# Attention stage tail and the start of the merge: earlier score products, spatial-gating product and its rounding moved into the last stage, and the third gate projected in the score banks

A Trainium2 kernel in raw Bass, reviewed for correctness before it was run.

## The reference

~~~python
import jax
import jax.numpy as jnp
from jax import lax
import numpy as np
D_MODEL = 1024
BATCH = 1
SEQ = 512
DEPTH = 2
DEC_BATCH = 1
DEC_SEQ = 64
PAST_LEN = 1024
CHUNK = 64
HEAD_DIM = 64
A_HEADS = 4
A_WIDTH = A_HEADS * HEAD_DIM
A_BAND_CHUNKS = 8
A_WINDOW = A_BAND_CHUNKS * CHUNK
REL_MAX = 128
REL_SIZE = REL_MAX + CHUNK
B_HEADS = 8
B_WIDTH = B_HEADS * HEAD_DIM
Q_BLOCK = 128
C_GROUPS = 4
C_GROUP_W = 64
C_WIDTH = C_GROUPS * C_GROUP_W
C_CHUNK = 128
N_BRANCH = 3
P_TOTAL = 3 * A_WIDTH + 3 * B_WIDTH + B_HEADS + 2 * C_WIDTH + N_BRANCH * D_MODEL
D_FF = 2752
FFN_RES = 0.5
N_MOD = 9
RMS_EPS = 1e-6
NEG_INF = -1e30
FORGET_BIAS_INIT = 3.0
kernel_name = "hybrid_streaming_encoder_step"
def rmsnorm(x, g):
    xf = x.astype(jnp.float32)
    y = xf * lax.rsqrt(jnp.mean(xf * xf, axis=-1, keepdims=True) + RMS_EPS)
    return (y * g.astype(jnp.float32)).astype(x.dtype)
def adaln(c, w_ada, b_ada):
    return jnp.split(jax.nn.silu(c) @ w_ada + b_ada, N_MOD, axis=-1)
def pre_mod(h, g_pre, shift, scale):
    return rmsnorm(h, g_pre) * (1 + scale[:, None, :]) + shift[:, None, :]
def post_add(h, y, g_post, gate, weight):
    return h + weight * gate[:, None, :] * rmsnorm(y, g_post)
def swiglu(x, w1, w2):
    g, u = jnp.split(x @ w1, 2, axis=-1)
    return (jax.nn.silu(g) * u) @ w2
def in_proj_split(x, w_in, b_forget, c_vnorm_g):
    B, T, _ = x.shape
    sizes = [A_WIDTH] * 3 + [B_WIDTH] * 3 + [B_HEADS] + [C_WIDTH] * 2
    cuts = [int(i) for i in np.cumsum(sizes)]
    qa, ka, va, qb, kb, vb, fb, uc, vc, gl = jnp.split(x @ w_in, cuts, axis=-1)
    def heads(t, h):
        return t.reshape(B, T, h, HEAD_DIM)
    logf = jax.nn.log_sigmoid(fb.astype(jnp.float32) + b_forget.astype(jnp.float32))
    vc = rmsnorm(vc, c_vnorm_g)
    return (heads(qa, A_HEADS), heads(ka, A_HEADS), heads(va, A_HEADS),
            heads(qb, B_HEADS), heads(kb, B_HEADS), heads(vb, B_HEADS), logf, uc, vc, gl)
def band_attention(q, k, v, q_pos, k_pos, rel_bias):
    s = jnp.einsum('bqhd,bkhd->bhqk', q, k).astype(jnp.float32) * (HEAD_DIM ** -0.5)
    rel = jnp.clip(q_pos[:, None] - k_pos[None, :], -(CHUNK - 1), REL_MAX) + (CHUNK - 1)
    s = s + rel_bias.astype(jnp.float32)[:, rel][None]
    qc = q_pos[:, None] // CHUNK
    kc = k_pos[None, :] // CHUNK
    mask = (kc <= qc) & (kc >= qc - A_BAND_CHUNKS) & (k_pos[None, :] >= 0)
    s = jnp.where(mask[None, None], s, NEG_INF)
    p = jax.nn.softmax(s, axis=-1).astype(v.dtype)
    return jnp.einsum('bhqk,bkhd->bqhd', p, v)
def band_attention_prompt(q, k, v, rel_bias):
    B, T = q.shape[:2]
    pad = ((0, 0), (A_WINDOW, 0), (0, 0), (0, 0))
    kp = jnp.pad(k, pad)
    vp = jnp.pad(v, pad)
    band = A_WINDOW + CHUNK
    def one_chunk(c):
        start = c * CHUNK
        qc = lax.dynamic_slice_in_dim(q, start, CHUNK, axis=1)
        kc = lax.dynamic_slice_in_dim(kp, start, band, axis=1)
        vc = lax.dynamic_slice_in_dim(vp, start, band, axis=1)
        q_pos = start + jnp.arange(CHUNK)
        k_pos = start - A_WINDOW + jnp.arange(band)
        return band_attention(qc, kc, vc, q_pos, k_pos, rel_bias)
    out = lax.map(one_chunk, jnp.arange(T // CHUNK))
    return jnp.moveaxis(out, 0, 1).reshape(B, T, A_HEADS, HEAD_DIM)
def fox_block(q, k, v, f_q, f_k, q_pos, k_pos):
    s = jnp.einsum('bqhd,bkhd->bhqk', q, k).astype(jnp.float32) * (HEAD_DIM ** -0.5)
    s = s + jnp.swapaxes(f_q, 1, 2)[..., :, None] - jnp.swapaxes(f_k, 1, 2)[..., None, :]
    mask = k_pos[None, :] <= q_pos[:, None]
    s = jnp.where(mask[None, None], s, NEG_INF)
    p = jax.nn.softmax(s, axis=-1).astype(v.dtype)
    return jnp.einsum('bhqk,bkhd->bqhd', p, v)
def fox_prompt(q, k, v, logf):
    B, T = q.shape[:2]
    F = jnp.cumsum(logf, axis=1)
    pos = jnp.arange(T)
    def one_block(i):
        start = i * Q_BLOCK
        qb = lax.dynamic_slice_in_dim(q, start, Q_BLOCK, axis=1)
        fq = lax.dynamic_slice_in_dim(F, start, Q_BLOCK, axis=1)
        return fox_block(qb, k, v, fq, F, start + jnp.arange(Q_BLOCK), pos)
    out = lax.map(one_block, jnp.arange(T // Q_BLOCK))
    return jnp.moveaxis(out, 0, 1).reshape(B, T, B_HEADS, HEAD_DIM)
def spatial_gating(u, v, w_s, b_s):
    B, T, _ = u.shape
    L = min(T, C_CHUNK)
    tri = jnp.tril(jnp.ones((L, L), w_s.dtype))
    wm = w_s[:, :L, :L] * tri
    vr = v.reshape(B, T // L, L, C_GROUPS, C_GROUP_W)
    mixed = jnp.einsum('gij,bnjgc->bnigc', wm, vr) + jnp.swapaxes(b_s[:, :L], 0, 1)[None, None, :, :, None]
    return u * mixed.reshape(B, T, C_WIDTH)
def merge_branches(oa, ob, oc, gl, b_gate, w_br_a, w_br_b, w_br_c, w_out):
    B, T = oa.shape[:2]
    ga, gb, gc = jnp.split(jax.nn.sigmoid(gl + b_gate), N_BRANCH, axis=-1)
    m = (ga * (oa.reshape(B, T, A_WIDTH) @ w_br_a)
         + gb * (ob.reshape(B, T, B_WIDTH) @ w_br_b)
         + gc * (oc @ w_br_c))
    return m @ w_out
def mixer_prompt(x, w_in, b_forget, a_rel_bias, c_vnorm_g, c_spatial_w, c_spatial_b,
                 b_gate, w_br_a, w_br_b, w_br_c, w_out):
    T = x.shape[1]
    qa, ka, va, qb, kb, vb, logf, uc, vc, gl = in_proj_split(x, w_in, b_forget, c_vnorm_g)
    oa = band_attention_prompt(qa, ka, va, a_rel_bias)
    ob = fox_prompt(qb, kb, vb, logf)
    oc = spatial_gating(uc, vc, c_spatial_w, c_spatial_b)
    y = merge_branches(oa, ob, oc, gl, b_gate, w_br_a, w_br_b, w_br_c, w_out)
    rows = min(A_WINDOW, T)
    return y, (ka[:, T - rows:], va[:, T - rows:], kb, vb, logf)
def mixer_sample(x, a_k, a_v, b_k, b_v, b_logf, w_in, b_forget, a_rel_bias, c_vnorm_g,
                 c_spatial_w, c_spatial_b, b_gate, w_br_a, w_br_b, w_br_c, w_out):
    Tn = x.shape[1]
    past = b_k.shape[1]
    rows = a_k.shape[1]
    qa, ka, va, qb, kb, vb, logf, uc, vc, gl = in_proj_split(x, w_in, b_forget, c_vnorm_g)
    q_pos = past + jnp.arange(Tn)
    ka_all = jnp.concatenate([a_k, ka], axis=1)
    va_all = jnp.concatenate([a_v, va], axis=1)
    oa = band_attention(qa, ka_all, va_all, q_pos, past - rows + jnp.arange(rows + Tn), a_rel_bias)
    kb_all = jnp.concatenate([b_k, kb], axis=1)
    vb_all = jnp.concatenate([b_v, vb], axis=1)
    F = jnp.cumsum(jnp.concatenate([b_logf.astype(jnp.float32), logf], axis=1), axis=1)
    ob = fox_block(qb, kb_all, vb_all, F[:, past:], F, q_pos, jnp.arange(past + Tn))
    oc = spatial_gating(uc, vc, c_spatial_w, c_spatial_b)
    y = merge_branches(oa, ob, oc, gl, b_gate, w_br_a, w_br_b, w_br_c, w_out)
    return y, (ka_all[:, Tn:], va_all[:, Tn:], kb, vb, logf, vc)
def setup_inputs(seed: int = 0) -> dict:
    key = jax.random.key(seed)
    ks = jax.random.split(key, 26)
    def nrm(k, shape, s=1.0):
        return jax.random.normal(k, shape, jnp.float32) * s
    a_rows = min(A_WINDOW, PAST_LEN)
    return {
        "x_prompt": nrm(ks[0], (BATCH, SEQ, D_MODEL)),
        "x_sample": nrm(ks[1], (DEC_BATCH, DEC_SEQ, D_MODEL)),
        "c_prompt": nrm(ks[2], (BATCH, D_MODEL)),
        "c_sample": nrm(ks[3], (DEC_BATCH, D_MODEL)),
        "cache_a_k": nrm(ks[4], (DEPTH, DEC_BATCH, a_rows, A_HEADS, HEAD_DIM)),
        "cache_a_v": nrm(ks[5], (DEPTH, DEC_BATCH, a_rows, A_HEADS, HEAD_DIM)),
        "cache_b_k": nrm(ks[6], (DEPTH, DEC_BATCH, PAST_LEN, B_HEADS, HEAD_DIM)),
        "cache_b_v": nrm(ks[7], (DEPTH, DEC_BATCH, PAST_LEN, B_HEADS, HEAD_DIM)),
        "cache_b_logf": jax.nn.log_sigmoid(FORGET_BIAS_INIT + nrm(ks[8], (DEPTH, DEC_BATCH, PAST_LEN, B_HEADS))),
        "w_ada": nrm(ks[9], (DEPTH, D_MODEL, N_MOD * D_MODEL), 0.5 * D_MODEL ** -0.5),
        "b_ada": nrm(ks[10], (DEPTH, N_MOD * D_MODEL), 0.02),
        "norm_g": 1.0 + nrm(ks[11], (DEPTH, 6, D_MODEL), 0.01),
        "ffn_w1": nrm(ks[12], (DEPTH, 2, D_MODEL, 2 * D_FF), D_MODEL ** -0.5),
        "ffn_w2": nrm(ks[13], (DEPTH, 2, D_FF, D_MODEL), D_FF ** -0.5),
        "w_in": nrm(ks[14], (DEPTH, D_MODEL, P_TOTAL), D_MODEL ** -0.5),
        "b_forget": FORGET_BIAS_INIT + nrm(ks[15], (DEPTH, B_HEADS), 0.1),
        "b_gate": nrm(ks[16], (DEPTH, N_BRANCH * D_MODEL), 0.02),
        "a_rel_bias": nrm(ks[17], (DEPTH, A_HEADS, REL_SIZE), 0.5),
        "c_vnorm_g": 1.0 + nrm(ks[18], (DEPTH, C_WIDTH), 0.01),
        "c_spatial_w": nrm(ks[19], (DEPTH, C_GROUPS, C_CHUNK, C_CHUNK), C_CHUNK ** -0.5),
        "c_spatial_b": 1.0 + nrm(ks[20], (DEPTH, C_GROUPS, C_CHUNK), 0.1),
        "w_br_a": nrm(ks[21], (DEPTH, A_WIDTH, D_MODEL), A_WIDTH ** -0.5),
        "w_br_b": nrm(ks[22], (DEPTH, B_WIDTH, D_MODEL), B_WIDTH ** -0.5),
        "w_br_c": nrm(ks[23], (DEPTH, C_WIDTH, D_MODEL), C_WIDTH ** -0.5),
        "w_out": nrm(ks[24], (DEPTH, D_MODEL, D_MODEL), D_MODEL ** -0.5),
    }
def reference(x_prompt, x_sample, c_prompt, c_sample, cache_a_k, cache_a_v, cache_b_k, cache_b_v,
              cache_b_logf, w_ada, b_ada, norm_g, ffn_w1, ffn_w2, w_in, b_forget, b_gate, a_rel_bias,
              c_vnorm_g, c_spatial_w, c_spatial_b, w_br_a, w_br_b, w_br_c, w_out):
    hp, hs = x_prompt, x_sample
    sp = [[] for _ in range(5)]
    ss = [[] for _ in range(6)]
    for l in range(DEPTH):
        mp = adaln(c_prompt, w_ada[l], b_ada[l])
        ms = adaln(c_sample, w_ada[l], b_ada[l])
        g = norm_g[l]
        mw = (w_in[l], b_forget[l], a_rel_bias[l], c_vnorm_g[l], c_spatial_w[l], c_spatial_b[l],
              b_gate[l], w_br_a[l], w_br_b[l], w_br_c[l], w_out[l])
        hp = post_add(hp, swiglu(pre_mod(hp, g[0], mp[0], mp[1]), ffn_w1[l, 0], ffn_w2[l, 0]), g[1], mp[2], FFN_RES)
        hs = post_add(hs, swiglu(pre_mod(hs, g[0], ms[0], ms[1]), ffn_w1[l, 0], ffn_w2[l, 0]), g[1], ms[2], FFN_RES)
        yp, st_p = mixer_prompt(pre_mod(hp, g[2], mp[3], mp[4]), *mw)
        hp = post_add(hp, yp, g[3], mp[5], 1.0)
        ys, st_s = mixer_sample(pre_mod(hs, g[2], ms[3], ms[4]), cache_a_k[l], cache_a_v[l], cache_b_k[l],
                                cache_b_v[l], cache_b_logf[l], *mw)
        hs = post_add(hs, ys, g[3], ms[5], 1.0)
        hp = post_add(hp, swiglu(pre_mod(hp, g[4], mp[6], mp[7]), ffn_w1[l, 1], ffn_w2[l, 1]), g[5], mp[8], FFN_RES)
        hs = post_add(hs, swiglu(pre_mod(hs, g[4], ms[6], ms[7]), ffn_w1[l, 1], ffn_w2[l, 1]), g[5], ms[8], FFN_RES)
        for lst, st in zip(sp, st_p):
            lst.append(st)
        for lst, st in zip(ss, st_s):
            lst.append(st)
    new_a_k_prompt, new_a_v_prompt, new_b_k_prompt, new_b_v_prompt, new_b_logf_prompt = [jnp.stack(s, 0) for s in sp]
    new_a_k_sample, new_a_v_sample, new_b_k_sample, new_b_v_sample, new_b_logf_sample, new_c_v_sample = [jnp.stack(s, 0) for s in ss]
    return (hp, hs, new_a_k_prompt, new_a_v_prompt, new_b_k_prompt, new_b_v_prompt, new_b_logf_prompt,
            new_a_k_sample, new_a_v_sample, new_b_k_sample, new_b_v_sample, new_b_logf_sample, new_c_v_sample)
_drawn_inputs = setup_inputs
def setup_inputs(seed=0):
    import zlib
    import numpy as np
    out = dict(_drawn_inputs(seed))
    spreads = {}
    factors = {'cache_b_logf': 46.388,
     'norm_g': 5.156,
     'b_gate': 8.0,
     'a_rel_bias': 3.011,
     'c_vnorm_g': 22.884,
     'cache_b_v': 3.444,
     'b_forget': 4.128}
    for name, (base, spread) in spreads.items():
        noise = np.random.default_rng([zlib.crc32(name.encode()), seed]).standard_normal(out[name].shape)
        drawn = base * np.exp(spread * noise) if base else spread * noise
        out[name] = jnp.asarray(drawn.astype(out[name].dtype))
    for name, factor in factors.items():
        out[name] = (out[name] * factor).astype(out[name].dtype)
    return out
~~~

## The kernel before

This version passed the check below.

Parts that the change does not touch are left out, as marked.

~~~python
import numpy as np
import concourse.bass as bass
from concourse import mybir
F32 = mybir.dt.float32
F32R = mybir.dt.float32r
ACT = mybir.ActivationFunctionType
ALU = mybir.AluOpType
AXX = mybir.AxisListType.X
P = 128
D_MODEL = 1024
SEQ = 512
DEC = 64
TOK = SEQ + DEC
HALF = TOK // 2
DEPTH = 2
PAST = 1024
A_WIN = 512
HD = 64
A_HEADS, B_HEADS = 4, 8
CHUNK = 64
REL_MAX = 128
C_GROUPS = 4
D_FF = 2752
KD = D_MODEL // P
KF = -(-D_FF // P)
N_MOD = 9
N_ADA = N_MOD * KD
NT = 5
EPS = 1e-6
NEG = -1e30
FAR = 3e38
A_PAIRS, B_PAIRS = A_HEADS // 2, B_HEADS // 2
NP = A_PAIRS + B_PAIRS
UNITS = 10
TWINS = UNITS // 2
SEGS_A, SEGS_B = 12, 14
NSEG = B_PAIRS * SEGS_B + A_PAIRS * SEGS_A
PROBS = 3
STRIP = 640
EST, VAR, R1 = range(3)
SHIFT, TOTAL_P, INVERSE = range(3)
NCONST, NMASK = 2, 3
IDENT, ONES = range(NCONST)
TRI_GT, CAUSAL, TRI_LE = range(NMASK)
SH = 2
XW = 608
ALIGN = 128
GAP = 512
TRI = 3 * KD
CHUNK_TILES = KD
CHUNK_COLS = CHUNK_TILES * P
SLOTS = 5
F1_CHUNKS = 2 * KF - 1
TAIL = D_FF - (KF - 1) * P
assert 2 * TAIL == P
CHUNKS = [("f1a", F1_CHUNKS), ("f2a", KF), ("tri", 3 * (NP + 1)), ("uc", 2), ("gate", 4 * KD), ("out", KD),
          ("f1b", F1_CHUNKS), ("f2b", KF)]
GROUPS = [("f1a", KF - 1, KF - 1), ("f2a", KD // 2, KD // 2), ("tri", 2 * NP + 1, NP + 1), ("uc", 1, 1),
          ("gate", 3 * KD, 3 * KD), ("out", 4, 3), ("f1b", KF - 1, KF - 1), ("f2b", KD // 2, KD // 2)]
N_MODS = DEPTH * N_MOD
FIRST_MODS = (1, 0)
RING_FROM = 2 * KD
ADA_PART = {(0, "a"): (16, 64), (0, "b"): (64, 96), (1, "a"): (96, 144), (1, "b"): (144, 144)}
ADA_COLS = 256
# ... lines 65 to 71 left out
GROUP_AT, GROUP_N = running(GROUPS)
TOTAL = DEPTH * CHUNK_N
def chunk(l, ph, i):
    return l * CHUNK_N + CHUNK_AT[ph][0] + i
F1_SLOTS = KF - 2
# ... lines 77 to 84 left out
BOTH = (0, 1)
F2_PIECES = [(o, BOTH) for o in range(KD - 1)] + [(KD - 1, (0,)), (KD - 1, (1,))]
BANDS = 4
BAND = P // BANDS
LATE_SUMS = {1: (0, BANDS), 5: (1, 0), 7: (1, BANDS)}
BANDS_AT = 2
TURN_F_AT, TURN_V_AT = KD + 1, KD + 4
SQUARES = ({3: (0, 1, 2, 3), 5: (4, 5), 7: (6, 7)}, {1: (0, 1), 3: (2, 3), 5: (4, 5), 7: (6, 7)})
OUT_HALVED = (KD - 3, KD - 2, KD - 1)
OUT_PIECES = [(o, BOTH) for o in range(KD - 3)] + [(o, (b,)) for b in BOTH for o in OUT_HALVED]
PIECES = (F2_PIECES, OUT_PIECES, F2_PIECES)
PIECE_AT = (0, len(F2_PIECES), len(F2_PIECES) + len(OUT_PIECES))
N_PIECES = sum(len(x) for x in PIECES)
HALVES_AT = (0, 1, 1 + len(OUT_HALVED))
N_HALVES = 2 + len(OUT_HALVED)
MIX_AT = SLOTS - 1
TAIL_AT = SLOTS - 2
H_GROUPS = ((0, 1), (1, 2), (2, 4), (4, 6), (6, 8))
OUT_H = ((0, 4), (4, 6), (6, 8))
# ... lines 104 to 112 left out
def columns(b):
    return slice(b * HALF, (b + 1) * HALF)
def moving(b):
    return columns(0) if b == 0 else slice(HALF, TOK + SH)
def spans(halves):
# ... lines 118 to 123 left out
class Signal:
    def __init__(self, nc, name, per_layer, slots=0, step=1):
        self.sem = nc.alloc_semaphore(name)
# ... lines 127 to 131 left out
UNIT = [(hh, i) for i in (0, 4, 3, 2, 1) for hh in (0, 1)]
SAMPLE = 1
LEAD = 11
STAGE_ENDS = (35, 59, 83, 107, 130, (NP - 1) * TRI + 4 * KD)
HEAD_WORK = (1, 1, 2, 2, 1, 2, 1, 1)
WORK = HEAD_WORK + (1, 1, 1, 1) * (TWINS - 1)
HEAD_UNITS = (0, 0, 0, 0, 1, 1, 1, 2)
# ... lines 139 to 169 left out
def build_program(nc, ins, outs):
# ... lines 171 to 233 left out
    SC = PAST + DEC
# ... lines 235 to 266 left out
    ps = nc.alloc_psum_tensor("ps", [P, 8, 512], F32)
    pair = [ps[:, 2 * p:2 * p + 2, 0:HALF] for p in range(4)]
    sum_y = [ps[:, bank, 0:HALF] for bank in (4, 7)]
    def shifted(p):
        return ps[:, 2 * p + 1, HALF:HALF + SH]
    ada_ps = ps[:, 6, 0:ADA_COLS]
# ... lines 273 to 281 left out
    scratch = nc.dram_tensor("f_scratch", (DEPTH, B_HEADS, SEQ + SC), F32, kind="Internal").ap()
    def two(ap):
        return ap.rearrange("p (b n) -> p b n", b=2)
    S = lambda *a, **k: Signal(nc, *a, **k)
# ... lines 286 to 398 left out
    def _(sp):
# ... lines 400 to 412 left out
        def mixer_inputs(l):
# ... lines 414 to 418 left out
            sp.dma_start(mask[:, :, :], ins["mask"]).then_inc(mix_in.sem, 16)
            sp.dma_start(b_gate[:, :, :].rearrange("p a b -> p (a b)"), row_of("b_gate", l)).then_inc(mix_in.sem, 16)
            sp.dma_start(cache_k[:, :], row_of("ck_b", l * B_PAIRS)).then_inc(first_ck_in.sem, 16)
            sp.dma_start(cache_v[:, :, :].rearrange("p t n -> p (t n)"), row_of("cv_b", l * B_PAIRS)
                         ).then_inc(first_cv_in.sem, 16)
        def load(l, ph, i, src, index):
            c = chunk(l, ph, i)
            if c >= SLOTS:
                sp.wait_ge(chunk_done.sem, chunk_done.done(0, c - SLOTS))
            sp.dma_start(w_in[:, c % SLOTS, :], src[index:index + 1, :, :].rearrange("a p n -> p (a n)")
                         ).then_inc(raw_full[c % SLOTS].sem, 16)
# ... lines 430 to 466 left out
    def _(pe):
        credits(pe, [prob_turned, o_summed])
        mm, turn_in = nc.tensor.matmul, nc.tensor.transpose
        def split_tile(out, c, t, hi, lo, cols, first, last, halves=BOTH):
            s = c % SLOTS
            wh, wl = w_hi[:, s, t * P:(t + 1) * P], w_lo[:, s, t * P:(t + 1) * P]
# ... lines 473 to 478 left out
        def tail_tile(out, c, t, halves):
# ... lines 480 to 484 left out
            return r
        def chunk_ready(c):
            pe.wait_ge(lo_ready.sem, lo_ready.done(0, c))
        def pair_free(l, ph, p, i):
            pe.wait_ge(acc_free[p].sem, acc_free[p].free(l, GROUP_AT[ph][p] + i))
        def whole_chunk(l, ph, i, p, group, hi, lo, cols, gate=None):
            c = chunk(l, ph, i)
            chunk_ready(c)
            pair_free(l, ph, p, group)
            for t in range(KD):
                if gate is not None:
                    gate(t)
                r = split_tile(p, c, t, hi[:, t, :], lo[:, t, :], cols, t == 0, t == KD - 1)
            r.then_inc(chunk_done.sem, 1)
        def x_half(l, ph, s, k, b):
            return split_tile(s, chunk(l, ph, s), k, x_hi[:, k, :], x_lo[:, k, :], moving, k == 0, k == KD - 1, (b,))
# ... lines 501 to 515 left out
        def first_group(l, ph, n):
            j = (l, n - 1) if n else (l - 1, 2)
            first = (l, n) == (0, 0)
            def some(b, group, ks):
                for k in ks:
                    pe.wait_ge(x_ready.sem, x_ready.done(l, x_index(n, b, k)))
                    for s in group:
                        r = x_half(l, ph, s, k, b)
                        if b and k == KD - 1:
                            r.then_inc(chunk_done.sem, 1)
            for s in (0, 1):
                chunk_ready(chunk(l, ph, s))
# ... lines 528 to 591 left out
        def ffn(l, ab, n):
# ... lines 593 to 606 left out
            for o in range(KD - 1):
                pair_free(l, ph, o % 2, o // 2)
                for t in f2_tiles(o):
# ... lines 610 to 619 left out
                    if t % CHUNK_TILES == CHUNK_TILES - 1:
                        r.then_inc(chunk_done.sem, 1)
                    elif k == KF - 1:
                        r.then_inc(f2_done.sem, 1)
# ... lines 624 to 626 left out
            for b in BOTH:
                for t in f2_tiles(o):
# ... lines 629 to 640 left out
                    if b and t % CHUNK_TILES == CHUNK_TILES - 1:
                        r.then_inc(chunk_done.sem, 1)
            if is_last(l, n):
                sum_of_y(l, n, 1)
        def out_products(l):
            for i in range(KD - 3):
                whole_chunk(l, "out", i, *y_pair(1, i), m_hi, m_lo, columns,
                            gate=(lambda t: pe.wait_ge(prod_lo.sem, prod_lo.done(l, KF + t))) if i == 0 else None)
            for b in BOTH:
                for i in OUT_HALVED:
# ... lines 651 to 655 left out
                    for k in range(KD):
                        if b and i == KD - 3 and k == 5:
                            sum_of_y(l, 1, 0)
                        r = split_tile(p, c, k, m_hi[:, k, :], m_lo[:, k, :], columns, k == 0, k == KD - 1, (b,))
                    r.then_inc(chunk_done.sem if b else y_half.sem, 1)
        def project(l, T, j0, j1):
            for j in range(j0, j1):
# ... lines 663 to 670 left out
        def project_tile(l, T, j):
# ... lines 672 to 677 left out
            if k == KD - 1:
                r.then_inc(chunk_done.sem, 1)
        def project_more(l, ph, j):
            s, k = j // KD, j % KD
# ... lines 682 to 686 left out
            if k == KD - 1:
                r.then_inc(chunk_done.sem, 1)
        def projected(l, st):
            at, left = [STAGE_ENDS[st - 1] if st else LEAD], stage_work(st)
# ... lines 691 to 742 left out
        def stage(l, st, cached, seg0, work):
            base = st * UNITS
            def scores(pair_no, e=0):
                _, i, m, _, _, segs = unit_shape(2 * pair_no, cached)
                c0, c1 = segs[e]
                pe.wait_ge(scores_taken.sem, scores_taken.free(l, seg0 + segment(2 * pair_no + 1, e, cached)))
                if i == 4 and e == 0:
                    landed = ck_in.done(l, st - 1) if st else first_ck_in.done(l, 0)
# ... lines 751 to 759 left out
            def turn(u):
# ... lines 761 to 764 left out
                if nb > 8:
                    pe.wait_ge(o_taken.sem, o_taken.free(l, st * TWINS + u // 2))
                for b in range(nb):
                    w = min(P, nk - b * P)
                    out = turned[0:w, b * m:(b + 1) * m] if b < 8 else turned_more[0:w, :]
                    r = turn_in(out, prob[0:m, u % PROBS, b * P:b * P + w], const[0:m, IDENT, 0:m])
                r.then_inc(prob_turned.sem, 1)
            def weigh(pair_no):
                n, u = st * TWINS + pair_no, 2 * pair_no
                _, i, m, nk, nb, _ = unit_shape(u, cached)
# ... lines 775 to 791 left out
            pe.wait_ge(v_staged.sem, v_staged.done(l, st))
            pe.wait_ge(o_taken.sem, o_taken.free(l, st * TWINS))
            for t in range(NT):
                m = P if t < 4 else DEC
                out = turned[:, t * P:(t + 1) * P] if t < 4 else v_more
                r = turn_in(out, v_st[:, t * P:t * P + m], const[:, IDENT, :])
            r.then_inc(v_turned.sem, 1)
            work()
            pe.wait_ge(q_staged.sem, q_staged.done(l, st))
            pe.wait_ge(k_staged.sem, k_staged.done(l, st))
            scores(0)
            work()
            scores(SAMPLE)
            work()
            turn(0)
            work()
            scores(SAMPLE, 1)
            turn(1)
            work()
            if cached == PAST:
                scores(SAMPLE, 2)
            work()
            pe.wait_ge(v_ready.sem, v_ready.done(l, st))
            weigh(0)
            work()
            for pair_no in range(1, TWINS):
                if pair_no + 1 < TWINS:
                    scores(pair_no + 1)
                for u in (2 * pair_no, 2 * pair_no + 1):
                    work()
                    turn(u)
                work()
                weigh(pair_no)
                work()
        def merge(l):
            for m in range(KD):
                if m:
                    whole_chunk(l, "gate", 4 * m, 0, 3 * m, x_hi, x_lo, moving)
                    whole_chunk(l, "gate", 4 * m + 1, 1, 3 * m, x_hi, x_lo, moving)
                whole_chunk(l, "gate", 4 * m + 2, 0, 3 * m + 1, x_hi, x_lo, moving)
                c = chunk(l, "gate", 4 * m + 3)
                chunk_ready(c)
                if m == 0:
                    pe.wait_ge(o_taken.sem, o_taken.done(l, NP * TWINS + 1))
                for t0, t1, p, group in ((0, 2, 1, 1), (2, 6, 0, 2), (6, 8, 1, 2)):
                    pair_free(l, "gate", p, 3 * m + group)
                    for t in range(t0, t1):
                        r = split_tile(p, c, t, o_hi[:, t, :], o_lo[:, t, :], columns, t == t0, t == t1 - 1)
                    r.then_inc(branch_done.sem if t1 < KD else chunk_done.sem, 1)
        pe.wait_ge(start_in.sem, start_in.done(0, 1))
        start_squares()
        pe.wait_ge(cond_ready.sem, cond_ready.done(0, 0))
        first_ada(FIRST_MODS[0])
        for l in range(DEPTH):
            ffn(l, "a", 0)
            before_pairs(l)
            pe.wait_ge(mix_ready.sem, mix_ready.done(l, 0))
            for b in range(B_PAIRS):
                stage(l, b, PAST, b * SEGS_B, projected(l, b))
            for a in range(A_PAIRS):
                stage(l, B_PAIRS + a, A_WIN, B_PAIRS * SEGS_B + a * SEGS_A, projected(l, B_PAIRS + a))
# ... lines 853 to 856 left out
    def _(act):
# ... lines 858 to 860 left out
        def split_hi():
# ... lines 862 to 865 left out
            act.wait_ge(raw_full[c % SLOTS].sem, raw_full[c % SLOTS].done(0, c // SLOTS))
            copy(w_hi[:, c % SLOTS, :], w_in[:, c % SLOTS, :]).then_inc(hi_ready.sem, 1)
        def chunk_over(l, ph, i):
            act.wait_ge(chunk_done.sem, chunk_done.done(0, chunk(l, ph, i)))
        def ffn_up(l, ab):
            ph, at = "f1" + ab, (0 if ab == "a" else KF + KD)
# ... lines 872 to 881 left out
            for i in range(KF - 1):
# ... lines 883 to 892 left out
                act.wait_ge(hid_ready.sem, hid_ready.done(l, mine + i))
                copy(hid_hi[:, i, :], hid[:, i, :]).then_inc(prod_hi.sem, 1)
                if i > 1:
                    split_hi()
# ... lines 897 to 900 left out
            act.wait_ge(hid_ready.sem, hid_ready.done(l, mine + KF - 1))
            copy(hid_hi[:, KF - 1, :], tail_hid[:, :]).then_inc(prod_hi.sem, 1)
        def first_raw(l, ab):
            ph = "f1" + ab
# ... lines 905 to 911 left out
        def take_bands(l, j):
            act.wait_ge(bands_ready.sem, bands_ready.done(l, j))
            A(two(sq_h[:, 0, :]), pair[3], ACT.Copy, scale=1.0 / BAND).then_inc(bands_taken.sem, 1)
        def estimate_h(l, j):
            act.wait_ge(sum_h_ready.sem, sum_h_ready.done(l, j))
# ... lines 917 to 919 left out
        def evict(l, j, p):
# ... lines 921 to 923 left out
            if halves == BOTH:
                A(two(sq[:, n % 2, 0:TOK]), pair[out], ACT.Square).then_inc(sq_ready.sem, 1)
            else:
                A(sq[:, n % 2, columns(halves[0])], pair[out][:, halves[0], :], ACT.Square).then_inc(sq_ready.sem, 1)
            for b, g, part in spans(halves):
                r = A(z[:, o, part], pair[out][:, b, part.start - b * HALF:part.stop - b * HALF],
# ... lines 930 to 946 left out
        def high_shift(l, n):
            copy(x_hi[:, :, TOK:TOK + SH], shifts(l, n)).then_inc(shift_high.sem, 1)
        def full_tiles(l, j, done):
            act.preload_act_table_set("natural_log_exp_and_others")
# ... lines 951 to 1018 left out
        def start_estimate():
# ... lines 1020 to 1022 left out
            act.wait_ge(start_summed.sem, start_summed.done(0, 0))
            A(two(start_bands[:, :]), start_ps, ACT.Copy, scale=1.0 / BAND).then_inc(start_taken.sem, 1)
            act.wait_ge(start_stat.sem, start_stat.done(0, 0))
            A(two(rms[:, EST, :]), start_ps, ACT.Ln, scale=1.0 / D_MODEL, bias=eps_t[:, 0:1])
# ... lines 1027 to 1080 left out
        def stage(l, st, cached, seg0, o_tile, last):
# ... lines 1082 to 1084 left out
            copy(v_tok[:, 0:4, :].rearrange("p t n -> p (t n)"), turned)
            copy(v_tok[0:DEC, 4, :], v_more).then_inc(v_ready.sem, 1)
            def expo(u):
                hh, i, m, nk, nb, _ = unit_shape(u, cached)
                p = u % PROBS
                act.wait_ge(scores_taken.sem, scores_taken.done(l, seg0 + last_of_unit(u, cached)))
                A(prob[0:m, p, 0:nk], prob[0:m, p, 0:nk], ACT.Exp, scale=-1.0, bias=row[0:m, SHIFT, p:p + 1],
                  accum_out=row[0:m, TOTAL_P, p:p + 1]).then_inc(exp_ready.sem, 1)
            def take_turned(u):
                hh, i, m, nk, nb, _ = unit_shape(u, cached)
                n = base + u
                act.wait_ge(prob_turned.sem, prob_turned.done(l, n))
                act.wait_ge(o_summed.sem, o_summed.free(l, st * TWINS + u // 2))
                part = nk % P
                full = nb - 1 if part else nb
                r = copy(prob_t[:, hh, 0:full * m], turned[:, 0:full * m])
                if part:
                    src = turned[0:part, full * m:nb * m] if full < 8 else turned_more[0:part, :]
                    r = copy(prob_t[0:part, hh, full * m:nb * m], src)
                r.then_inc(prob_t_ready.sem, 1)
            def take_o(pair_no):
                _, i, m, _, _, _ = unit_shape(2 * pair_no, cached)
                n = st * TWINS + pair_no
                act.wait_ge(o_summed.sem, o_summed.done(l, n))
                copy(o_hi[:, o_tile, i * P:i * P + m], att_out[:, 0:m]).then_inc(o_high.sem, 1)
            expo(0)
            expo(1)
            for u in range(UNITS):
                if u and u % 2 == 0:
                    take_o(u // 2 - 1)
                take_turned(u)
                if u == 1:
                    expo(2)
                if 0 < u < UNITS - 2:
                    expo(u + 2)
                if last and u == taken_at(st, 2):
                    take_v(l, st + 2)
                if u in (3, 6):
                    split_hi()
                if last and u == UNITS - 3:
                    stage_q(l, st + 1)
            take_o(TWINS - 1)
        def merge(l):
            act.preload_act_table(ACT.Sigmoid)
            for m in range(KD):
                g0, g1 = GROUP_AT["gate"]
                for br, (s, group) in enumerate(((0, g0 + 3 * m), (1, g1 + 3 * m), (0, g0 + 3 * m + 1))):
                    if m or br == 2:
                        split_hi()
                    act.wait_ge(acc_free[s].sem, acc_free[s].done(l, group))
                    for g, part in ((0, slice(0, SEQ)), (1, slice(SEQ, TOK))):
                        r = A(sig[:, br, part], sig[:, br, part], ACT.Sigmoid, bias=c_col[:, br, g:g + 1])
                    r.then_inc(sig_ready.sem, 1)
                split_hi()
                act.wait_ge(merged.sem, merged.done(l, m))
                copy(m_hi[:, m, :], msum[:, :]).then_inc(prod_hi.sem, 1)
        act.wait_ge(cond_in.sem, cond_in.done(0, 0))
        act.wait_ge(eps_ready.sem, eps_ready.done(0, 0))
        A(cond_s[:, 0:2 * KD], cond[:, :, :].rearrange("p k g -> p (k g)"), ACT.Silu).then_inc(cond_ready.sem, 1)
        act.wait_ge(h_in.sem, h_in.done(0, 0))
        start_estimate()
        split_hi()
        split_hi()
        act.wait_ge(start_folded.sem, start_folded.done(0, 0))
        for b in BOTH:
            for k in range(KD):
                make_x(0, 0, b, k)
                if (b, k) == (0, 1):
                    split_hi()
        act.wait_ge(ada_added.sem, ada_added.done(0, 1))
        high_shift(0, 0)
        split_hi()
        split_hi()
        for l in range(DEPTH):
            ffn_up(l, "a")
            ffn_down(l, "a", 0)
            before_pairs(l)
            for b in range(B_PAIRS):
                stage(l, b, PAST, b * SEGS_B, b + A_PAIRS, True)
            seg0 = B_PAIRS * SEGS_B
            stage(l, B_PAIRS, A_WIN, seg0, 0, True)
            stage(l, B_PAIRS + 1, A_WIN, seg0 + SEGS_A, 1, False)
            for c in (0, 1):
                act.wait_ge(oc_made.sem, oc_made.done(l, c))
                copy(o_hi[:, NP + c, :], nxt[:, c, :]).then_inc(o_high.sem, 1)
            act.wait_ge(kv_free.sem, kv_free.done(l, NP - 1))
            merge(l)
            out_down(l)
            ffn_up(l, "b")
            ffn_down(l, "b", 2)
    @block.vector
    def _(dve):
        credits(dve, [acc_free[1], y_added, scores_taken, o_taken])
        V = nc.vector
        begun = [0]
        def split_lo():
            c = begun[0]
            if c == TOTAL:
                return
            begun[0] += 1
            s = c % SLOTS
            dve.wait_ge(hi_ready.sem, hi_ready.done(0, c))
            V.tensor_tensor(w_lo[:, s, :], w_in[:, s, :], w_hi[:, s, :], ALU.subtract).then_inc(lo_ready.sem, 1)
        def ffn_up(l, ab):
            ph, at = "f1" + ab, (0 if ab == "a" else KF + KD)
            mine = 0 if ab == "a" else KF
# ... lines 1191 to 1193 left out
            for i in range(KF - 1):
                if i == 0:
                    dve.wait_ge(acc_free[0].sem, acc_free[0].done(l, GROUP_AT[ph][0]))
                    V.tensor_tensor(sil[:, 0, :], sil[:, 0, :], r2[:, :], ALU.mult).then_inc(g_scaled.sem, 1)
                    dve.wait_ge(acc_free[1].sem, acc_free[1].done(l, GROUP_AT[ph][1]))
                    V.tensor_tensor(hid[:, 0, :], hid[:, 0, :], r2[:, :], ALU.mult)
                elif i == 1:
                    dve.wait_ge(alt_taken.sem, alt_taken.done(l, ab == "b"))
                    V.tensor_tensor(sil[:, 1, :], sil[:, 1, :], r2[:, :], ALU.mult).then_inc(g_scaled.sem, 1)
                    split_lo()
                    dve.wait_ge(chunk_done.sem, chunk_done.done(0, chunk(l, ph, 3)))
                    take(hid[:, 1, :], 1, 3).then_inc(acc_free[1].sem, 1)
                else:
                    dve.wait_ge(chunk_done.sem, chunk_done.done(0, chunk(l, ph, 2 * i)))
                    take(sil[:, i, :], 0, 2 * (i % 2)).then_inc(acc_free[0].sem, 1)
                    split_lo()
                    dve.wait_ge(chunk_done.sem, chunk_done.done(0, chunk(l, ph, 2 * i + 1)))
                    take(hid[:, i, :], 1, 2 * (i % 2) + 1).then_inc(acc_free[1].sem, 1)
                dve.drain()
# ... lines 1213 to 1224 left out
            i = KF - 1
            dve.wait_ge(chunk_done.sem, chunk_done.done(0, chunk(l, ph, 2 * i)))
            take(tail_gu[:, :], 0, 2 * (i % 2)).then_inc(acc_free[0].sem, 1)
            dve.drain()
# ... lines 1229 to 1241 left out
        def add_y(l, j, p):
# ... lines 1243 to 1251 left out
            else:
                dve.wait_ge(y_added.sem, y_added.done(l, n - 1))
                V.tensor_tensor(total, total, more, ALU.add).then_inc(y_added.sem, 1)
        def low_shift(l, n, index):
            dve.wait_ge(shift_high.sem, index)
# ... lines 1257 to 1486 left out
        def take_q(l, T):
            dve.wait_ge(chunk_done.sem, chunk_done.done(0, chunk(l, "tri", 3 * T)))
            if T > 1:
                dve.wait_ge(q_staged.sem, q_staged.done(l, T - 2))
            V.tensor_tensor(two(nxt[:, 0, :]), pair[0], two(r2[:, :]), ALU.mult)
            V.tensor_scalar(c_col[:, 3, :], shifted(0), HD ** -0.5, None, ALU.mult).then_inc(acc_free[0].sem, 1)
            dve.drain()
            dve.sem_inc(q_scaled.sem, 1)
        def take_k(l, T):
            dve.wait_ge(chunk_done.sem, chunk_done.done(0, chunk(l, "tri", 3 * T + 1)))
            take(nxt[:, 1, :], 1, 4).then_inc(acc_free[1].sem, 1)
            dve.drain()
        def take_v(l, T):
            dve.wait_ge(chunk_done.sem, chunk_done.done(0, chunk(l, "tri", 3 * T + 2)))
            if T > 1:
                dve.wait_ge(v_staged.sem, v_staged.done(l, T - 2))
            take(nxt[:, 2, :], 0, 5).then_inc(acc_free[0].sem, 1)
            dve.drain()
            dve.sem_inc(v_scaled.sem, 1)
        def take_u(l, c):
            dve.wait_ge(chunk_done.sem, chunk_done.done(0, chunk(l, "uc", c)))
            if c == 0:
                dve.wait_ge(q_staged.sem, q_staged.done(l, NP - 1))
            take(nxt[:, c, :], c, 6 + c).then_inc(acc_free[c].sem, 1)
        def stage_k(l, st):
            if st:
                dve.wait_ge(scores_ready.sem, scores_ready.done(l, last_segment(st - 1)))
            dve.wait_ge(kv_free.sem, kv_free.free(l, st))
            for g, part in ((0, slice(0, SEQ)), (1, slice(SEQ, TOK))):
                r = V.tensor_scalar(k_st[:, part], nxt[:, 1, part], c_col[:, 4, g:g + 1], None, ALU.add)
            r.then_inc(k_staged.sem, 1)
        def stage(l, st, cached, seg0, o_tile, last):
            base = st * UNITS
            is_b = cached == PAST
            def logits(u, part=slice(None)):
                hh, i, m, nk, nb, segs = unit_shape(u, cached)
                p, first = u % PROBS, part.start in (None, 0)
                if first:
                    dve.wait_ge(prob_turned.sem, prob_turned.done(l, base + last_user(u)))
                if first and is_b and hh == 0 and i in (0, 4):
                    sem = decay_s_in if i else decay_p_in
                    dve.wait_ge(sem.sem, sem.done(l, st))
                if not is_b and u == 0:
                    dve.wait_ge(strip_in.sem, strip_in.done(l, st - B_PAIRS))
                if first and is_b and hh == 0:
                    late = decay_p[:, :, i * P:i * P + P] if i < 4 else decay_s[0:m, :, PAST:SC]
                    causal = mask[0:m, CAUSAL:CAUSAL + 1, 0:m].to_broadcast((m, 2, m))
                    V.tensor_tensor(own_decay[0:m, :, 0:m], late, causal, ALU.add)
                    dve.drain()
                shift = row[0:m, SHIFT, p:p + 1]
                for e, (c0, c1) in list(enumerate(segs))[part]:
                    bank = score[hh]
                    dve.wait_ge(scores_ready.sem, scores_ready.done(l, seg0 + segment(u, e, cached)))
                    for k0, k1 in ((c0, nk - m), (nk - m, nk)) if is_b and c0 < nk - m < c1 else ((c0, c1),):
# ... lines 1541 to 1549 left out
                        r = V.tensor_tensor_reduce(prob[0:m, p, k0:k1], bank[0:m, k0 - c0:k1 - c0], d, -1.0,
                                                   shift if k0 else FAR, ALU.add, ALU.min, shift)
                    r.then_inc(scores_taken.sem, 1)
            def normalize(u):
                m, nk, p = *unit_shape(u, cached)[2:4], u % PROBS
# ... lines 1555 to 1557 left out
                V.tensor_scalar(prob[0:m, p, 0:nk], prob[0:m, p, 0:nk], row[0:m, INVERSE, p:p + 1], None, ALU.mult
                                ).then_inc(norm_ready.sem, 1)
            def take_o(pair_no):
                _, i, m, _, _, _ = unit_shape(2 * pair_no, cached)
                n, cols = st * TWINS + pair_no, slice(i * P, i * P + m)
                dve.wait_ge(o_high.sem, o_high.done(l, n))
                V.tensor_tensor(o_lo[:, o_tile, cols], att_out[:, 0:m], o_hi[:, o_tile, cols], ALU.subtract
                                ).then_inc(o_taken.sem, 1)
            if last:
                take_q(l, st + 2)
            else:
                take_u(l, 0)
            split_lo()
            logits(0)
            logits(1)
            for u in range(UNITS):
                if u % 2 == 0:
                    normalize(u)
                    normalize(u + 1)
                if u and u % 2 == 0:
                    take_o(u // 2 - 1)
                if u == 1:
                    for e in range(len(unit_shape(2 * SAMPLE, cached)[5])):
                        logits(2, slice(e, e + 1))
                        logits(3, slice(e, e + 1))
                elif 1 < u < UNITS - 2:
                    logits(u + 2)
                if u in (4, 7):
                    split_lo()
                if not last and u == taken_at(st, 1):
                    take_u(l, 1)
                if last and u == taken_at(st, 1):
                    take_k(l, st + 2)
                if last and u == taken_at(st, 2):
                    take_v(l, st + 2)
                if last and u == max(UNITS - 3, taken_at(st, 1)):
                    stage_k(l, st + 1)
            take_o(TWINS - 1)
        def merge(l):
            for m in range(KD):
                g0, g1 = GROUP_AT["gate"]
                for br, s in enumerate((0, 1, 0)):
                    if m or br == 2:
                        split_lo()
                    dve.wait_ge(chunk_done.sem, chunk_done.done(0, chunk(l, "gate", 4 * m + br)))
                    V.tensor_tensor(two(sig[:, br, :]), pair[s], two(r2[:, :]), ALU.mult)
                    V.tensor_scalar(c_col[:, br, :], shifted(s), b_gate[:, br, m:m + 1], None, ALU.add
                                    ).then_inc(acc_free[s].sem, 1)
                split_lo()
                if m:
                    dve.wait_ge(prod_hi.sem, prod_hi.done(l, KF + m - 1))
                dve.wait_ge(sig_ready.sem, sig_ready.done(l, 3 * m))
                dve.wait_ge(branch_done.sem, branch_done.done(l, 2 * m))
                V.tensor_tensor(two(msum[:, :]), two(sig[:, 0, :]), pair[1], ALU.mult).then_inc(acc_free[1].sem, 1)
                dve.wait_ge(sig_ready.sem, sig_ready.done(l, 3 * m + 1))
                dve.wait_ge(branch_done.sem, branch_done.done(l, 2 * m + 1))
                V.tensor_tensor(two(mtmp[:, :]), two(sig[:, 1, :]), pair[0], ALU.mult).then_inc(acc_free[0].sem, 1)
                dve.drain()
                V.tensor_tensor(msum[:, :], msum[:, :], mtmp[:, :], ALU.add)
                dve.drain()
                dve.wait_ge(sig_ready.sem, sig_ready.done(l, 3 * m + 2))
                dve.wait_ge(chunk_done.sem, chunk_done.done(0, chunk(l, "gate", 4 * m + 3)))
                V.tensor_tensor(two(mtmp[:, :]), two(sig[:, 2, :]), pair[1], ALU.mult).then_inc(acc_free[1].sem, 1)
                dve.drain()
                V.tensor_tensor(msum[:, :], msum[:, :], mtmp[:, :], ALU.add).then_inc(merged.sem, 1)
                dve.wait_ge(prod_hi.sem, prod_hi.done(l, KF + m))
                V.tensor_tensor(m_lo[:, m, :], msum[:, :], m_hi[:, m, :], ALU.subtract).then_inc(prod_lo.sem, 1)
        V.memset(c_stat[:, :, :], 1.0)
# ... lines 1626 to 1637 left out
            for k in range(KD):
                x_low(0, 0, b, k)
                if (b, k) == (0, 1):
                    split_lo()
            if b == 0:
                start_rms()
        first_ada(FIRST_MODS[1])
        low_shift(0, 0, 1)
        dve.drain()
        dve.sem_inc(start_shift.sem, 1)
        split_lo()
        split_lo()
        for l in range(DEPTH):
            ffn_up(l, "a")
            ffn_down(l, "a", 0)
            before_pairs(l)
            for b in range(B_PAIRS):
                stage(l, b, PAST, b * SEGS_B, b + A_PAIRS, True)
            seg0 = B_PAIRS * SEGS_B
            stage(l, B_PAIRS, A_WIN, seg0, 0, True)
            stage(l, B_PAIRS + 1, A_WIN, seg0 + SEGS_A, 1, False)
            dve.drain()
            for c in (0, 1):
                for g, part in ((0, slice(0, SEQ)), (1, slice(SEQ, TOK))):
                    V.scalar_tensor_tensor(out=nxt[:, c, part], in0=nxt[:, c, part], scalar=c_col[:, 6 + c, g:g + 1],
                                           in1=c_mix[:, c, part], op0=ALU.add, op1=ALU.mult)
            dve.drain()
            dve.sem_inc(oc_made.sem, 2)
            for c in (0, 1):
                dve.wait_ge(o_high.sem, o_high.done(l, NP * TWINS + c))
                V.tensor_tensor(o_lo[:, NP + c, :], nxt[:, c, :], o_hi[:, NP + c, :], ALU.subtract
                                ).then_inc(o_taken.sem, 1)
            dve.wait_ge(kv_free.sem, kv_free.done(l, NP - 1))
            merge(l)
            out_down(l)
            ffn_up(l, "b")
            ffn_down(l, "b", 2)
    @block.gpsimd
    def _(pool):
        pool.sem_inc(kv_free.sem, kv_free.slots)
        def dma(dst, src, signal):
            nc.gpsimd.dma_start(dst, src).then_inc(signal.sem, 16)
        def row_of(name, index):
            return ins[name][index:index + 1, :, :].rearrange("a p n -> (a p) n")
        def ada_load(l, ab, s):
            for n in ada_slot(l, ab, s):
                if n >= RING_FROM + 2:
                    pool.wait_ge(ada_used.sem, ada_used.done(0, n - 2 - RING_FROM))
                else:
# ... lines 1687 to 1713 left out
        def stage(l, st, k_tile, v_tile, after):
# ... lines 1715 to 1720 left out
            if after is None:
                return
            pool.wait_ge(o_summed.sem, o_summed.done(l, st * TWINS + SAMPLE))
            if after == "b":
                seen = st * SEGS_B + last_of_unit(2 * SAMPLE + 1, PAST)
                pool.wait_ge(scores_taken.sem, scores_taken.done(l, seen))
                caches(l, "b", l * B_PAIRS + st + 1)
                decay_rows(l, st + 1, decay_s, SEQ, SEQ + SC, decay_s_in)
            else:
                caches(l, "a", l * A_PAIRS + st + 1 - B_PAIRS)
            pool.wait_ge(scores_taken.sem, scores_taken.done(l, last_segment(st)))
            if after == "b":
                decay_rows(l, st + 1, decay_p, 0, SEQ, decay_p_in)
# ... lines 1734 to 1822 left out
OUTS = {"h": (P, KD, TOK), "kv": (DEPTH, P, 12, TOK), "logf": (DEPTH, P, NT * B_HEADS), "vc": (DEPTH, DEC, 256),
        "roll_k": (DEPTH, A_WIN - DEC, A_HEADS * HD), "roll_v": (DEPTH, A_WIN - DEC, A_HEADS * HD)}
def kernel(**inputs):
# ... lines 1826 to 1829 left out
    ins = {k: nc.dram_tensor(f"in_{k}", a.shape, mybir.dt.from_np(a.dtype), kind="ExternalInput").ap()
           for k, a in arrays.items()}
    outs = {k: nc.dram_tensor(f"out_{k}", s, F32, kind="ExternalOutput").ap() for k, s in OUTS.items()}
# ... lines 1833 to 1853 left out
~~~

## The change

The change shortens the gap between the last attention stage and the branch merge. The PE issues each pair's score products before the filler projection instead of after it. The spatial-gating product moves into the last stage on the vector engine, and the scalar engine copies its high part before the final attention output. The first block's third gate is projected into pair 2, the score banks that have just fallen idle, so it need not wait for pair 0 to be evacuated.

~~~diff
--- before.py
+++ after.py
@@ -812,24 +812,35 @@
                 scores(SAMPLE, 2)
             work()
             pe.wait_ge(v_ready.sem, v_ready.done(l, st))
             weigh(0)
+            scores(2)
             work()
             for pair_no in range(1, TWINS):
-                if pair_no + 1 < TWINS:
-                    scores(pair_no + 1)
                 for u in (2 * pair_no, 2 * pair_no + 1):
                     work()
                     turn(u)
                 work()
                 weigh(pair_no)
+                if pair_no + 2 < TWINS:
+                    scores(pair_no + 2)
                 work()
+        def third_gate(l):
+            c = chunk(l, "gate", 2)
+            chunk_ready(c)
+            pe.wait_ge(scores_taken.sem, scores_taken.done(l, NSEG - 1))
+            for t in range(KD):
+                r = split_tile(2, c, t, x_hi[:, t, :], x_lo[:, t, :], moving, t == 0, t == KD - 1)
+            r.then_inc(chunk_done.sem, 1)
         def merge(l):
             for m in range(KD):
                 if m:
                     whole_chunk(l, "gate", 4 * m, 0, 3 * m, x_hi, x_lo, moving)
                     whole_chunk(l, "gate", 4 * m + 1, 1, 3 * m, x_hi, x_lo, moving)
-                whole_chunk(l, "gate", 4 * m + 2, 0, 3 * m + 1, x_hi, x_lo, moving)
+                if m:
+                    whole_chunk(l, "gate", 4 * m + 2, 0, 3 * m + 1, x_hi, x_lo, moving)
+                else:
+                    third_gate(l)
                 c = chunk(l, "gate", 4 * m + 3)
                 chunk_ready(c)
                 if m == 0:
                     pe.wait_ge(o_taken.sem, o_taken.done(l, NP * TWINS + 1))
@@ -1122,8 +1133,12 @@
                 if u in (3, 6):
                     split_hi()
                 if last and u == UNITS - 3:
                     stage_q(l, st + 1)
+            if not last:
+                for c in (0, 1):
+                    act.wait_ge(oc_made.sem, oc_made.done(l, c))
+                    copy(o_hi[:, NP + c, :], nxt[:, c, :]).then_inc(o_high.sem, 1)
             take_o(TWINS - 1)
         def merge(l):
             act.preload_act_table(ACT.Sigmoid)
             for m in range(KD):
@@ -1163,11 +1178,8 @@
                 stage(l, b, PAST, b * SEGS_B, b + A_PAIRS, True)
             seg0 = B_PAIRS * SEGS_B
             stage(l, B_PAIRS, A_WIN, seg0, 0, True)
             stage(l, B_PAIRS + 1, A_WIN, seg0 + SEGS_A, 1, False)
-            for c in (0, 1):
-                act.wait_ge(oc_made.sem, oc_made.done(l, c))
-                copy(o_hi[:, NP + c, :], nxt[:, c, :]).then_inc(o_high.sem, 1)
             act.wait_ge(kv_free.sem, kv_free.done(l, NP - 1))
             merge(l)
             out_down(l)
             ffn_up(l, "b")
@@ -1507,8 +1519,16 @@
             dve.wait_ge(chunk_done.sem, chunk_done.done(0, chunk(l, "uc", c)))
             if c == 0:
                 dve.wait_ge(q_staged.sem, q_staged.done(l, NP - 1))
             take(nxt[:, c, :], c, 6 + c).then_inc(acc_free[c].sem, 1)
+        def mix_u():
+            dve.drain()
+            for c in (0, 1):
+                for g, part in ((0, slice(0, SEQ)), (1, slice(SEQ, TOK))):
+                    V.scalar_tensor_tensor(out=nxt[:, c, part], in0=nxt[:, c, part], scalar=c_col[:, 6 + c, g:g + 1],
+                                           in1=c_mix[:, c, part], op0=ALU.add, op1=ALU.mult)
+            dve.drain()
+            dve.sem_inc(oc_made.sem, 2)
         def stage_k(l, st):
             if st:
                 dve.wait_ge(scores_ready.sem, scores_ready.done(l, last_segment(st - 1)))
             dve.wait_ge(kv_free.sem, kv_free.free(l, st))
@@ -1585,8 +1605,10 @@
                 if u in (4, 7):
                     split_lo()
                 if not last and u == taken_at(st, 1):
                     take_u(l, 1)
+                if not last and u == UNITS - 4:
+                    mix_u()
                 if last and u == taken_at(st, 1):
                     take_k(l, st + 2)
                 if last and u == taken_at(st, 2):
                     take_v(l, st + 2)
@@ -1599,10 +1621,11 @@
                 for br, s in enumerate((0, 1, 0)):
                     if m or br == 2:
                         split_lo()
                     dve.wait_ge(chunk_done.sem, chunk_done.done(0, chunk(l, "gate", 4 * m + br)))
-                    V.tensor_tensor(two(sig[:, br, :]), pair[s], two(r2[:, :]), ALU.mult)
-                    V.tensor_scalar(c_col[:, br, :], shifted(s), b_gate[:, br, m:m + 1], None, ALU.add
+                    p = 2 if (m, br) == (0, 2) else s
+                    V.tensor_tensor(two(sig[:, br, :]), pair[p], two(r2[:, :]), ALU.mult)
+                    V.tensor_scalar(c_col[:, br, :], shifted(p), b_gate[:, br, m:m + 1], None, ALU.add
                                     ).then_inc(acc_free[s].sem, 1)
                 split_lo()
                 if m:
                     dve.wait_ge(prod_hi.sem, prod_hi.done(l, KF + m - 1))
@@ -1655,15 +1678,8 @@
                 stage(l, b, PAST, b * SEGS_B, b + A_PAIRS, True)
             seg0 = B_PAIRS * SEGS_B
             stage(l, B_PAIRS, A_WIN, seg0, 0, True)
             stage(l, B_PAIRS + 1, A_WIN, seg0 + SEGS_A, 1, False)
-            dve.drain()
-            for c in (0, 1):
-                for g, part in ((0, slice(0, SEQ)), (1, slice(SEQ, TOK))):
-                    V.scalar_tensor_tensor(out=nxt[:, c, part], in0=nxt[:, c, part], scalar=c_col[:, 6 + c, g:g + 1],
-                                           in1=c_mix[:, c, part], op0=ALU.add, op1=ALU.mult)
-            dve.drain()
-            dve.sem_inc(oc_made.sem, 2)
             for c in (0, 1):
                 dve.wait_ge(o_high.sem, o_high.done(l, NP * TWINS + c))
                 V.tensor_tensor(o_lo[:, NP + c, :], nxt[:, c, :], o_hi[:, NP + c, :], ALU.subtract
                                 ).then_inc(o_taken.sem, 1)
~~~

## The check

The check is the build for the chip, then a run in the instruction-level simulator with its race detector on. The run must end, and the outputs must be finite and agree with the reference within bounds. The ways it can end:

A. it passes
B. a data race: two accesses to the same memory (SBUF, PSUM or DRAM) that nothing orders, a PSUM bank conflict among them
C. a semaphore race: a wait that different increments can meet, or an increment or clear that is not ordered with a wait and can change what the wait sees
D. deadlock or hang: instructions wait on each other for ever, whether the build finds the cycle, the simulator stops, or the run times out
E. NaN or inf turns up in an output or on the way
F. wrong values: finite, but they differ from the reference by more than the check allows
G. a read of memory that was never written or still holds another tile's data, or an access out of bounds
H. the build refuses the kernel: no space, an operand or instruction that the hardware rules do not allow, or a check of the builder such as low-precision accumulation
I. the chip stops the program with an error

## The review, before the run

**PE order of scores and work.** `scores(2)` now precedes the filler after `weigh(0)`, and `scores(pair_no + 2)` precedes the filler after `weigh(pair_no)`.
- The number of `work()` calls is unchanged.
- `scores(p+2)` waits until the logits of units 2p+2 and 2p+3 are taken, which DVE does by trip u = 2p+1. Those logits need only turns up to unit 2p, already issued.
- A cycle would need DVE to block, before that trip, on a chunk that finishes in the filler now placed behind the scores.
- Spreading the tiles over WORK by proportion, an estimate because `stage_work` is not shown, puts the k chunk (5 tiles) and uc1 (6 tiles) in the head. The v chunk (13 tiles) finishes about slot 11.
- The weight split at u = 4 needs the q or uc0 chunk, whose slot it reuses. The one at u = 7 comes after the logits that `scores(4)` needs. No deadlock found.

**Third gate.** It writes pair 2, banks 4 and 5, after `scores_taken.done(l, NSEG - 1)`.
- The declaration of `score` is not shown. The wait fits only if those are the score banks.
- DVE reads `pair[p]` and `shifted(p)` with p = 2 and still increments `acc_free[s]` with s = 0. Group counts for pairs 0 and 1 therefore stay at three per m.
- The branch product on pair 0, group 2, waits for that increment, so later writes to pair 2 follow the DVE read.
- `chunk_done` is still incremented in chunk order.

**mix_u.** It runs at u = 6 of the last stage. `take_u(l, 0)` ran at the stage start and `take_u(l, 1)` at `taken_at(5, 1)`, about unit 1. A drain precedes the product and another precedes `sem_inc(oc_made.sem, 2)`. ACT reads `nxt` only after `oc_made`. Safe.

**o_high, the least trusted place.** ACT used to increment it 30 times per layer in pair order, then twice for the two gating tiles. The waits are by index: DVE's `take_o(pair_no)` uses `o_high.done(l, n)` with n = st*TWINS + pair_no, and the gating tiles use `done(l, NP * TWINS + c)`.

In the last stage ACT now runs `take_o(0)` to `take_o(3)` (increments 26 to 29), then the two `o_hi[:, NP + c, :]` copies (30 and 31), then `take_o(TWINS - 1)` (32). DVE's last `take_o` has n = 29 and waits for 30 increments. The copy of gating tile 0 meets that, before ACT has waited for `o_summed.done(l, 29)` or written the last attention block.

DVE then executes `V.tensor_tensor(o_lo[:, o_tile, cols], att_out[:, 0:m], o_hi[:, o_tile, cols], ALU.subtract)`, with o_tile = 1 and columns 128 to 255. Two of its operands are unordered:
- `att_out` is being written by PE in `weigh(4)`. DVE has no `o_summed` wait of its own; it relied on ACT's increment to imply one.
- `o_hi[:, 1, 128:256]` is written by ACT two copies later. In layer 0 it has never been written. In layer 1 it does not yet hold that layer's value.

After `take_o(3)` DVE has no other wait before this instruction; `mix_u` and the `normalize` calls add none. ACT's later read of `att_out` can also meet the DVE read in the same bank. The Trainium skill's PSUM page says such accesses in one bank and quadrant are not arbitrated and raise a collision, reads against reads included.

The later gating waits for 31 and 32 are harmless, since both gating copies come before 32. PE's `o_taken` wait keeps the right total but passes on a bad `o_lo`.

All increments of `o_high` come from ACT in program order, so this is not an ambiguous semaphore. It is a wait bound to the wrong producer, leaving memory accesses unordered. A bad `o_lo` is the likely consequence if the run continues. The race detector should object first.

Chances: A 4%, B 80%, C 3%, D 3%, E 4%, F 2%, G 3%, H 1%, I 0%.

Forecast: B

## The result

The version failed with a data race.

~~~text
PsumBankConflict: PSUM bank conflict (core 0): DVE READ(ps) and the earlier PE WRITE(ps) both use PSUM bank 7, partitions 0-31, and nothing orders them: the earlier instruction is PE instruction #5205 and engine DVE is only synchronized with PE instructions through #5196. Two engines may not access one 2048-byte PSUM bank within the same 32-partition quadrant at the same time, reads included and whether or not their bytes overlap (here partitions 0-63 on PE and 0-127 on DVE): the bank is one single-ported RAM per partition and the hardware does not arbitrate. On trn2 the NEFF runs to completion and NRT reports TRAINIUM_NC_ERROR_TYPE_PSUM_COLLISION (NRT_EXEC_COMPLETED_WITH_ERR, code 1004), a colliding read can return corrupted data and a colliding Activation or DVE write is mostly dropped; measured for every pairing of a PE write, an Activation read or write and a DVE read or write in one block, clean across quadrants and across banks. Order the two with a semaphore wait, or put them on different banks. (neuron-cc's scheduler fences such pairs, in a pass concourse does not run; Tile serializes the accesses to each PSUM bank.)
Prior Instruction I-6735 :  PE Matmult out=[dt.float32@ps_set+3584:[[4096, 64], [1, 128]]] in=[dt.float32@prob_t_96_set+128:[[1152, 128], [1, 128]], dt.float32@v_tok_109_set+128:[[640, 128], [1, 64]]] start_tensor_calc=False stop_tensor_calc=True tile_size=(128, 64) tile_position=(0, 0) 
Current Instruction I-27723 : DVE TensorTensor wait:S[o_high]>=30 out=[dt.float32r@o_lo_88_set+704:[[4608, 128], [1, 128]]] in=[dt.float32@ps_set+3584:[[4096, 128], [1, 128]], dt.float32r@o_hi_87_set+704:[[4608, 128], [1, 128]]] op=AluOpType.subtract  update:S[o_taken]++1
~~~

## The repair

A later version passed the same check. Against the failing version:

~~~diff
--- before.py
+++ after.py
@@ -1574,19 +1574,19 @@
                 m, nk, p = *unit_shape(u, cached)[2:4], u % PROBS
                 dve.wait_ge(exp_ready.sem, exp_ready.done(l, base + u))
                 V.reciprocal(row[0:m, INVERSE, p:p + 1], row[0:m, TOTAL_P, p:p + 1])
                 dve.drain()
                 V.tensor_scalar(prob[0:m, p, 0:nk], prob[0:m, p, 0:nk], row[0:m, INVERSE, p:p + 1], None, ALU.mult
                                 ).then_inc(norm_ready.sem, 1)
             def take_o(pair_no):
                 _, i, m, _, _, _ = unit_shape(2 * pair_no, cached)
                 n, cols = st * TWINS + pair_no, slice(i * P, i * P + m)
-                dve.wait_ge(o_high.sem, o_high.done(l, n))
+                dve.wait_ge(o_high.sem, o_high.done(l, n + 2 * (n == NP * TWINS - 1)))
                 V.tensor_tensor(o_lo[:, o_tile, cols], att_out[:, 0:m], o_hi[:, o_tile, cols], ALU.subtract
                                 ).then_inc(o_taken.sem, 1)
             if last:
                 take_q(l, st + 2)
             else:
                 take_u(l, 0)
             split_lo()
             logits(0)
             logits(1)
@@ -1608,18 +1608,23 @@
                     take_u(l, 1)
                 if not last and u == UNITS - 4:
                     mix_u()
                 if last and u == taken_at(st, 1):
                     take_k(l, st + 2)
                 if last and u == taken_at(st, 2):
                     take_v(l, st + 2)
                 if last and u == max(UNITS - 3, taken_at(st, 1)):
                     stage_k(l, st + 1)
+            if not last:
+                for c in (0, 1):
+                    dve.wait_ge(o_high.sem, o_high.done(l, NP * TWINS - 1 + c))
+                    V.tensor_tensor(o_lo[:, NP + c, :], nxt[:, c, :], o_hi[:, NP + c, :], ALU.subtract
+                                    ).then_inc(o_taken.sem, 1)
             take_o(TWINS - 1)
         def merge(l):
             for m in range(KD):
                 g0, g1 = GROUP_AT["gate"]
                 for br, s in enumerate((0, 1, 0)):
                     if m or br == 2:
                         split_lo()
                     dve.wait_ge(chunk_done.sem, chunk_done.done(0, chunk(l, "gate", 4 * m + br)))
                     p = 2 if (m, br) == (0, 2) else s
@@ -1673,22 +1678,18 @@
         for l in range(DEPTH):
             ffn_up(l, "a")
             ffn_down(l, "a", 0)
             before_pairs(l)
             for b in range(B_PAIRS):
                 stage(l, b, PAST, b * SEGS_B, b + A_PAIRS, True)
             seg0 = B_PAIRS * SEGS_B
             stage(l, B_PAIRS, A_WIN, seg0, 0, True)
             stage(l, B_PAIRS + 1, A_WIN, seg0 + SEGS_A, 1, False)
-            for c in (0, 1):
-                dve.wait_ge(o_high.sem, o_high.done(l, NP * TWINS + c))
-                V.tensor_tensor(o_lo[:, NP + c, :], nxt[:, c, :], o_hi[:, NP + c, :], ALU.subtract
-                                ).then_inc(o_taken.sem, 1)
             dve.wait_ge(kv_free.sem, kv_free.done(l, NP - 1))
             merge(l)
             out_down(l)
             ffn_up(l, "b")
             ffn_down(l, "b", 2)
     @block.gpsimd
     def _(pool):
         pool.sem_inc(kv_free.sem, kv_free.slots)
         def dma(dst, src, signal):
~~~

## Which parts matter

Each of these was run through the same check:

- only the part of the repair at lines 1583 to 1583 (from `dve.wait_ge(o_high.sem, o_high.done(l, n))`) of the failing version: passed the check
- only the part of the repair at lines 1617 to 1617 (from `take_o(TWINS - 1)`) of the failing version: failed with a data race ("PsumBankConflict: PSUM bank conflict (core 0): DVE READ(ps) and the earlier Activation READ(ps) both use PSUM bank 7, partitions 0-31, and nothing orders them: the earlier instruction is Activation instruction #504 and engine DVE is only synchronized with Activation instructions through #503. Two engines may not access one 2048-byte PSUM bank within the same 32-partition quadrant at the same time, reads included and whether or not their bytes overlap (here partitions 0-127 on Activation and 0-127 on DVE): the bank is one single-ported RAM per partition a")
- only the part of the repair at lines 1682 to 1685 (from `for c in (0, 1):`) of the failing version: failed with a data race, as before

## Why

**The fault.** `o_high` is a counter, and its waits go by position. DVE's `take_o` waits with `dve.wait_ge(o_high.sem, o_high.done(l, n))`, n = st * TWINS + pair_no. That holds only while ACT's own `take_o` for block n makes increment n + 1 or an earlier one.

Before the change ACT made 30 such increments per layer (NP = 6 stages of TWINS = 5). The two spatial-gating copies then made numbers 31 and 32.

The change moves those copies inside the last stage, ahead of `take_o(TWINS - 1)`. In that stage st = 5, so ACT's order is:
- `take_o(0)` to `take_o(3)`: increments 26 to 29.
- `copy(o_hi[:, NP + c, :], nxt[:, c, :])` for c = 0 and 1: increments 30 and 31.
- `take_o(4)`, after its wait on `o_summed`: increment 32.

DVE's order was not adjusted. Its last `take_o` has n = 29 and waits for 30, which the first gating copy supplies. DVE then reads `att_out` and `o_hi[:, o_tile, cols]`. DVE has no `o_summed` wait there; it relied on ACT's increment to imply PE had finished.

The message fits. The DVE instruction carries `wait:S[o_high]>=30`. Its output offset 704 is 576 + 128, that is `o_tile` 1, columns 128 to 255. PSUM offset 3584 is 7 × 512, bank 7. The earlier PE instruction multiplies `prob_t` by `v_tok` into that place on partitions 0-63. DVE is ordered only behind PE instruction #5196, and this is #5205. The threshold 30 places it in layer 0, taking `done(l, n)` as n + 1 plus 32 per earlier layer; the body of `Signal` is not shown.

**The repair.** The part at line 1583, alone, passed. It makes the wait `n + 2 * (n == NP * TWINS - 1)`, so the last block waits for increment 32. That is ACT's copy of the same block, which itself waited for `o_summed`. Both the PE writes and ACT's read of `att_out` then precede DVE's read, and `o_hi` has been written. This is a cure: the missing order exists.

With that part alone, the old gating loop stays after the stage and waits for 31 and 32. The gating copies are 30 and 31, so those waits are late but sufficient, and `o_taken` still counts 32 per layer.

The part at line 1617 adds the gating subtractions before `take_o`, with waits for 30 and 31. Alone it failed, now against ACT: DVE is synchronized through ACT instruction #503 and the conflicting read is #504. That fits DVE having waited for the second gating copy while ACT's next `att_out` copy stayed unordered. The gating waits are correct, but the last `take_o` still asks for 30.

The part at lines 1682 to 1685 only removes the old loop. Alone it failed as before. Lines 1617 and 1682 together move the two subtractions earlier; they belong together because the new loop and the old one each make two `o_taken` increments. By the code they do not remove the fault, since the last `take_o` would still wait for 30; no run of the two together is shown.

The reordered `scores`, `third_gate` and `mix_u` are not involved: all remain in the version that passed with line 1583 alone.

**Not settled.** Why the 1617 run names ACT rather than PE first is not shown. Nor is it shown what values the failing version would have produced had it run on.

## On a chip

Yes. By the code, nothing makes DVE wait for PE's last products or ACT's copy of them, so `o_lo` can be formed from an unfinished `att_out` and an `o_hi` block not yet written for this layer. If the accesses overlap in time, the Trainium skill's PSUM page says the bank is not arbitrated: a collision error is raised (status 1004) and the colliding read mostly returns wrong data; no chip run is shown.

## The review in hindsight

The forecast was right and named the failing instruction. The deciding step was numbering ACT's increments in the last stage, 26 to 29, then 30 and 31 for the gating copies, then 32. Setting that against the unchanged DVE wait gave "The copy of gating tile 0 meets that". The review then checked that DVE has no `o_summed` wait of its own, which turned a counting slip into an unordered access. It also rejected the semaphore-race letter for a sound reason: all `o_high` increments come from ACT in program order.

It predicted both the PE write and the ACT read as conflicting parties. The failing run shows the first, and the run of the part at line 1617 shows the second. Its finding that the later waits for 31 and 32 are harmless is borne out by line 1583 passing alone.

One claim went further than the text allows: "In layer 0 it has never been written" about `o_hi`. The writers visible above support it, but lines are left out and no run reports an unwritten read. The forecast did not depend on it. The doubts left over the score banks and the filler order are answered only for this check, by the same passing run.

## What to carry to other kernels

When a change moves an increment of a counting semaphore past other increments of the same semaphore, number the producer's increments again and set each beside the index every consumer waits for. A correct total does not show which event an intermediate count stands for. Look also for consumers that use one engine's increment as proof that a third engine has finished, as DVE did here with ACT for PE: they lose both orderings at once. For PSUM, order one engine's reads against another engine's reads in the same bank and quadrant too.
